# A change to a kernel

A Trainium2 kernel in raw Bass. Each change is traced through the code before it is run; then its result is given, and at the end why.

## The inputs

From the reference program:

~~~python
D_MODEL = 1024
BATCH = 1
SEQ = 256
DEPTH = 1
DEC_BATCH = 8
DEC_SEQ = 1
PAST_LEN = 2048
PAGE_SIZE = 128
D_MIX = D_MODEL
D_GMLP = D_MIX // 2
D_LRU = D_MIX - D_GMLP
GMLP_GROUPS = 4
GMLP_GROUP_DIM = D_GMLP // GMLP_GROUPS
CHUNK = 128
LRU_HEADS = 8
LRU_HEAD_DIM = D_LRU // LRU_HEADS
CONV_W = 4
LRU_C = 8.0
N_EXPERTS = 32
TOP_K = 4
D_FF_EXPERT = D_MODEL
SWIGLU_LIMIT = 7.0
SWIGLU_ALPHA = 1.702
PLE_DIM = 256
EPS = 1e-6
D_IN = 2 * D_GMLP + 2 * D_LRU
kernel_name = "hymba_gmlp_rglru_moe_decode_step"
F32 = jnp.float32
_drawn_inputs = setup_inputs
def setup_inputs(seed: int = 0) -> dict:
    key = jax.random.key(seed)
    ks = iter(jax.random.split(key, 40))
    nrm = lambda shape, s=1.0: jax.random.normal(next(ks), shape, F32) * s
    gain = lambda shape: 1.0 + nrm(shape, 0.05)
    u = jax.random.uniform(next(ks), (DEPTH, D_LRU), F32, 0.9, 0.999)
    s_root = u ** (1.0 / LRU_C)
    lam = jnp.log(s_root) - jnp.log1p(-s_root)
    return {
        "x_prompt": nrm((BATCH, SEQ, D_MODEL)),
        "x_sample": nrm((DEC_BATCH, DEC_SEQ, D_MODEL)),
        "state_conv": nrm((DEPTH, DEC_BATCH, CONV_W - 1, D_LRU)),
        "state_lru": nrm((DEPTH, DEC_BATCH, D_LRU), 0.5),
        "p_prompt": nrm((DEPTH, BATCH, SEQ, PLE_DIM)),
        "p_sample": nrm((DEPTH, DEC_BATCH, DEC_SEQ, PLE_DIM)),
        "g_mix": gain((DEPTH, D_MODEL)),
        "w_in": nrm((DEPTH, D_MODEL, D_IN), D_MODEL ** -0.5),
        "g_v": gain((DEPTH, D_GMLP)),
        "w_s": nrm((DEPTH, GMLP_GROUPS, CHUNK, CHUNK), 0.5 * CHUNK ** -0.5),
        "b_s": 1.0 + nrm((DEPTH, GMLP_GROUPS, CHUNK), 0.1),
        "conv_w": nrm((DEPTH, CONV_W, D_LRU), CONV_W ** -0.5),
        "conv_b": nrm((DEPTH, D_LRU), 0.01),
        "w_a": nrm((DEPTH, LRU_HEADS, LRU_HEAD_DIM, LRU_HEAD_DIM), LRU_HEAD_DIM ** -0.5),
        "b_a": nrm((DEPTH, LRU_HEADS, LRU_HEAD_DIM), 0.01),
        "w_x": nrm((DEPTH, LRU_HEADS, LRU_HEAD_DIM, LRU_HEAD_DIM), LRU_HEAD_DIM ** -0.5),
        "b_x": nrm((DEPTH, LRU_HEADS, LRU_HEAD_DIM), 0.01),
        "lam": lam,
        "g_oa": gain((DEPTH, D_GMLP)),
        "g_ob": gain((DEPTH, D_LRU)),
        "w_out": nrm((DEPTH, D_MIX, D_MODEL), D_MIX ** -0.5),
        "g_ffn": gain((DEPTH, D_MODEL)),
        "w_r": nrm((DEPTH, D_MODEL, N_EXPERTS), D_MODEL ** -0.5),
        "b_r": nrm((DEPTH, N_EXPERTS), 0.01),
        "w1": nrm((DEPTH, N_EXPERTS, D_MODEL, 2 * D_FF_EXPERT), D_MODEL ** -0.5),
        "b1": nrm((DEPTH, N_EXPERTS, 2 * D_FF_EXPERT), 0.01),
        "w2": nrm((DEPTH, N_EXPERTS, D_FF_EXPERT, D_MODEL), D_FF_EXPERT ** -0.5),
        "b2": nrm((DEPTH, N_EXPERTS, D_MODEL), 0.01),
        "g_ple": gain((DEPTH, D_MODEL)),
        "w_pg": nrm((DEPTH, D_MODEL, D_MODEL), D_MODEL ** -0.5),
        "b_pg": nrm((DEPTH, D_MODEL), 0.01),
        "w_pp": nrm((DEPTH, PLE_DIM, D_MODEL), PLE_DIM ** -0.5),
        "g_final": gain((D_MODEL,)),
    }
def setup_inputs(seed=0):
    import zlib
    import numpy as np
    out = dict(_drawn_inputs(seed))
    spreads = {}
    factors = {'b_a': 21.362,
     'b_x': 5.457,
     'b_r': 2.996,
     'b1': 8.0,
     'b2': 8.0,
     'g_ple': 8.0,
     'b_pg': 64.0}
    for name, (base, spread) in spreads.items():
        noise = np.random.default_rng([zlib.crc32(name.encode()), seed]).standard_normal(out[name].shape)
        drawn = base * np.exp(spread * noise) if base else spread * noise
        out[name] = __import__('jax').numpy.asarray(drawn.astype(out[name].dtype))
    for name, factor in factors.items():
        out[name] = (out[name] * factor).astype(out[name].dtype)
    return out
~~~

## The kernel

This version passes the check below. Parts that the changes do not touch are left out, as marked.

~~~python
from contextlib import ExitStack
import concourse.bass as bass
from concourse import mybir
ALU = mybir.AluOpType
ACT = mybir.ActivationFunctionType
AX = mybir.AxisListType
F32 = mybir.dt.float32
BF16 = mybir.dt.bfloat16
I32 = mybir.dt.int32
P = 128
VECTOR_ROWS = {"g_mix": (0, 8), "g_ffn": (8, 8), "g_ple": (16, 8), "conv_w": (24, 16), "conv_b": (40, 4),
               "lam": (44, 4), "b_a": (48, 4), "b_x": (52, 4), "g_oa": (56, 4), "g_ob": (60, 4)}
N_VECTOR_ROWS = 64
def decode_step(nc, a, out):
    SEQ, D = a["x_prompt"].shape[1:]
    NS = a["x_sample"].shape[0]
    DL = a["state_lru"].shape[2]
    NE, FF2 = a["w1"].shape[1], a["w1"].shape[3]
    FF = FF2 // 2
    PLE = a["w_pp"].shape[1]
    TAPS = a["conv_w"].shape[1]
    HEADS, HD = a["w_a"].shape[1], a["w_a"].shape[2]
    GROUPS = a["w_s"].shape[1]
# ... lines 24 to 27 left out
    T = SEQ + NS
    TILES = [(t, P) for t in range(SEQ // P)] + [(SEQ // P, NS)]
    NT = len(TILES)
    KD = D // P
    NB = DL // P
    HALF = 512
    assert D == 2 * HALF and FF == D and SEQ == 2 * P and GROUPS == NB and HD * 2 == P
    CAP = 64
    MAX_ROUNDS = -(-T // CAP)
    STEPS = NE * MAX_ROUNDS
    W1_SLOTS, W2_SLOTS = KD, FF // P // 2
# ... lines 39 to 45 stand in the diff
            return stack.enter_context(nc.sbuf_tensor(name, shape, dt))
        def sem(name):
            return ctx.enter_context(nc.semaphore(name))
        bank = [ctx.enter_context(nc.psum_tensor(f"bank{i}", [P, HALF], F32)) for i in range(8)]
        ring = sb("ring", [P, SLOTS, FF2])
        h = sb("h", [P, NT, D])
        hn = sb("hn", [P, NT, D])
        nT = sb("nT", [P, KD, T])
        b1_parts = sb("b1_parts", [P, FF2], BF16)
        ident = sb("ident", [P, P])
# ... lines 56 to 64 left out
        eps_col = sb("eps_col", [P, 1])
        sumsq = sb("sumsq", [P, NT])
        squares = sb("squares", [P, 2])
        rms = sb("rms", [P, NT])
        rstd = sb("rstd", [P, NT])
# ... lines 70 to 75 left out
        mix = ExitStack()
        NL = NE + TOP_K
        router_words = NT * (2 * NL + 5 * NE + NE // 2 + 8 + 2) + 8 + NT * PLE + PLE // P * T + 280 + 64
        lg = sb("lg", [P, NT, NL], stack=mix)
# ... lines 80 to 89 left out
        rounds = sb("rounds", [P, 8], stack=mix)
# ... lines 91 to 99 stand in the diff
        decay = sb("decay", [P, NB, T], stack=mix)
# ... lines 101 to 108 stand in the diff
        sums = sb("sums", [2 * NB, T], stack=mix)
# ... lines 110 to 117 left out
        wr = sb("wr", [P, KD, NE], stack=mix)
        br_row = sb("br_row", [P, NE], stack=mix)
# ... lines 120 to 125 stand in the diff
        pick = sb("pick", [P, NT, CAP], BF16, stack=moe)
        wpick = sb("wpick", [P, NT, 2 * CAP], stack=moe)
# ... lines 128 to 140 stand in the diff
        bpg = sb("bpg", [P, D], stack=moe)
        gfin = sb("gfin", [P, D], stack=moe)
        moe.close()
# ... lines 144 to 153 left out
        w_pp = ring[:, W1_SLOTS - 1, :].rearrange("p (k n) -> p k n", k=PLE // P)
# ... lines 155 to 163 left out
        router_in = sem("router_in")
# ... lines 165 to 171 left out
        stored = sem("stored")
# ... lines 173 to 177 left out
        turned = sem("turned")
# ... lines 179 to 184 stand in the diff
        rows_turned = sem("rows_turned")
        nT_dve = sem("nT_dve")
        nT_act = sem("nT_act")
# ... lines 188 to 218 left out
        yarstd_made = sem("yarstd_made")
        ya_ready = sem("ya_ready")
        b1_ready = sem("b1_ready")
# ... lines 222 to 227 left out
        picked_ready = sem("picked_ready")
# ... lines 229 to 234 stand in the diff
        moe_zeroed = sem("moe_zeroed")
# ... lines 236 to 248 left out
        wpick_turned = sem("wpick_turned")
        wpickT_ready = sem("wpickT_ready")
        y_ready = sem("y_ready")
        spread = sem("spread")
        h_added = sem("h_added")
# ... lines 254 to 258 left out
        pw_made = sem("pw_made")
        pw_ready = sem("pw_ready")
# ... lines 261 to 267 left out
        def vcol(name, k):
            return vecT[:, VECTOR_ROWS[name][0] + k:VECTOR_ROWS[name][0] + k + 1]
        def halves(n):
            return slice(n * HALF, (n + 1) * HALF)
        block = ctx.enter_context(nc.Block())
        @block.sync
        def _(sp):
            def load(dst, src, s, single_elements=False):
                sp.dma_start(dst, src, allow_slow_non_contiguous=single_elements).then_inc(s, 16)
# ... lines 277 to 283 left out
            for name, (r0, n) in VECTOR_ROWS.items():
                src = a[name][0]
                if name in ("b_a", "b_x"):
                    src = src.rearrange("(r q) j -> r (q j)", q=2)
                elif name == "conv_w":
                    src = src.rearrange("k (r j) -> (k r) j", j=P)
                else:
                    src = src.rearrange("(r j) -> r j", j=P)
# ... lines 292 to 297 left out
            for dst, name in ((wab, "w_a"), (wxb, "w_x")):
                src = a[name][0].rearrange("(b q) i j -> q i b j", q=2)
# ... lines 300 to 309 left out
            sp.wait_ge(rows_turned, KD)
# ... lines 311 to 317 left out
            def load_slot(j, e):
                if j < W1_SLOTS:
                    src = a["w1"][0][bass.ds(e, 1)][:, j * P:(j + 1) * P, :].rearrange("e p n -> p (e n)")
                    sp.dma_start(ring[:, j, :], src).then_inc(slot_in[j], 16)
                else:
                    m = j - W1_SLOTS
                    src = a["w2"][0][bass.ds(e, 1)][:, 2 * m * P:(2 * m + 2) * P, :].rearrange(
                        "e (q p) n -> p (e q) n", p=P)
                    sp.dma_start(ring[:, j, :].rearrange("p (q n) -> p q n", q=2), src).then_inc(slot_in[j], 16)
# ... lines 327 to 346 left out
            sp.wait_ge(h_added, NT)
            sp.wait_ge(stored, 16 * 6)
# ... lines 349 to 374 left out
            sp.wait_ge(stored, 16 * 12)
        @block.gpsimd
        def _(pool):
            pool_count = [0]
            def link(ins):
                pool_count[0] += 1
                ins.then_inc(pool_done, 1)
                pool.wait_ge(pool_done, pool_count[0])
# ... lines 383 to 396 left out
            link(pool.tensor_tensor(b1_rows, b1_rows, b1_parts[0:NE, :], ALU.subtract))
# ... lines 398 to 410 stand in the diff
            count = [0]
            def link(ins):
                count[0] += 1
                ins.then_inc(act_done, 1)
# ... lines 415 to 435 stand in the diff
            for blk in range(NB):
                z = bank[blk]
                act.wait_ge(z_made, blk + 1)
                act.activation(xpad[:, blk, 3:3 + SEQ], z[:, 0:SEQ], ACT.Copy).then_inc(z_taken, 1)
                act.activation(xpad[:, blk, 3 + SEQ:].rearrange("p (s k) -> p s k", k=4)[:, :, 3], z[:, SEQ:T],
                               ACT.Copy).then_inc(z_taken, 1)
            act.wait_ge(lam_abs_ready, 1)
            act.activation(lamt[:, 2, :], lamt[:, 1, :], ACT.Exp, scale=-1.0).then_inc(lam_exp_ready, 1)
            act.wait_ge(turned, 3)
            act.activation(wsT[:].rearrange("p g t -> p (g t)"), bank[7][:], ACT.Copy).then_inc(wsT_ready, 1)
# ... lines 446 to 449 left out
            def take_gate(dst, bias, first):
                for blk in range(NB):
                    act.wait_ge(gates_made, first + blk + 1)
# ... lines 453 to 468 left out
            act.activation(th[:], th[:], ACT.Sqrt).then_inc(mult_ready, 1)
# ... lines 470 to 474 left out
            act.activation(vss[:], vss[:], ACT.Sqrt, bias=eps_col[:], scale=1.0 / P).then_inc(vrms_ready, 1)
            take_gelu(yb, 2, (3,))
            act.wait_ge(news_turned, 1)
            act.activation(news_rows[:], bank[7][0:36, :], ACT.Copy).then_inc(news_taken, 1)
# ... lines 479 to 484 left out
            act.activation(sums[0:GROUPS, :], bank[4][0:GROUPS, 0:T], ACT.Sqrt, bias=eps_col[0:GROUPS, :],
                           scale=1.0 / P).then_inc(yarms_ready, 1)
# ... lines 487 to 528 stand in the diff
                act.wait_ge(gmin_ready, i + 1)
                act.activation(sig[:], gmin[:], ACT.Sigmoid, scale=ALPHA).then_inc(sig_ready, 1)
                act.wait_ge(act_turned, i + 1)
                act.activation(actT[:], bank[3][:], ACT.Copy).then_inc(actT_ready, 1)
                act.wait_ge(wpick_turned, i + 2)
                act.activation(wpickT[:], bank[0][:, 0:T], ACT.Copy).then_inc(wpickT_ready, 1)
                act.wait_ge(slots_free, (i + 1) * SLOTS)
                act.activation(y[:], bank[2][:], ACT.Copy).then_inc(y_ready, 1)
            for t in range(2):
                act.wait_ge(tail_turned, 2 * t + 2)
                for c in range(4):
                    act.activation(nT[:, 4 + c, t * P:(t + 1) * P], bank[3 + 4 * t][:, c * P:(c + 1) * P],
                                   ACT.Identity, scale=vcol("g_ple", 4 + c)).then_inc(tail_nT_act, 1)
            for t, rows in TILES:
                act.wait_ge(h_added, n * (2 * NT) + NT + 2 * t + 2)
                square_rows(t, rows, y_out[:, t, :])
            root_means()
            for i, t in enumerate(GATE_ORDER):
# ... lines 547 to 557 left out
                act.activation(rms[0:rows, t:t + 1], sumsq[0:rows, t:t + 1], ACT.Sqrt, bias=eps_col[0:rows, :],
                               scale=1.0 / D).then_inc(rms_ready, 1)
        @block.vector
        def _(dve):
            count = [0]
            def link(ins):
                count[0] += 1
                ins.then_inc(dve_done, 1)
                dve.wait_ge(dve_done, count[0])
            dve.memset(eps_col[:], EPS).then_inc(zeroed, 1)
            dve.memset(sumsq[:], 1.0).then_inc(zeroed, 1)
# ... lines 569 to 574 left out
            dve.scalar_tensor_tensor(out=junk, in0=h[:, 1, :], scalar=1.0, in1=h[:, 1, :], op0=ALU.mult,
                                     op1=ALU.mult, accum_out=sumsq[:, 1:2]).then_inc(square_mid, 1)
# ... lines 577 to 586 left out
            dve.memset(pos[:], -1.0)
# ... lines 588 to 605 stand in the diff
            dve.tensor_copy(pastT[:].rearrange("p b r -> p (b r)"), bank[1][:, 0:NB * 32]).then_inc(pastT_ready, 1)
            dve.wait_ge(pastT_ready, 1)
            sam = xpad[:, :, 3 + SEQ:].rearrange("p b (s k) -> p b s k", k=4)
# ... lines 609 to 681 left out
            dve.tensor_copy(news[:, :, 3 + 3 * NS:4 + 4 * NS], rg[:, :, SEQ - 1:T]).then_inc(news_ready, 1)
# ... lines 683 to 696 left out
            dve.reciprocal(sums[:], sums[:]).then_inc(ybrstd_ready, 1)
# ... lines 698 to 701 left out
            for g in range(GROUPS):
# ... lines 703 to 705 left out
                dve.tensor_tensor(xc[:, g, :], ya[:, g, :], ya[:, g, :], ALU.mult).then_inc(yasq_ready, 1)
# ... lines 707 to 710 left out
            dve.reciprocal(sums[0:GROUPS, :], sums[0:GROUPS, :]).then_inc(yarstd_ready, 1)
            for g in range(GROUPS):
# ... lines 713 to 719 stand in the diff
                        ins = dve.tensor_tensor(h[:, t, halves(m)], bank[MIX_BANKS[t] + m][:], h[:, t, halves(m)],
                                                ALU.add)
                else:
                    for q in range(2):
                        for m in range(2):
                            r0 = 32 * (2 * q + m)
                            ins = dve.tensor_tensor(h[0:NS, 2, halves(m)], bank[MIX_BANKS[t]][r0:r0 + NS, :],
                                                    h[0:NS, 2, halves(m)], ALU.add)
# ... lines 728 to 744 stand in the diff
            for t in range(NT):
                link(dve.max(top[:, t, :], lg[:, t, :]))
            dve.tensor_scalar(negmax[:], top[:, :, TOP_K], -1.0, None, ALU.mult).then_inc(negmax_ready, 1)
            for t in range(NT):
# ... lines 749 to 754 stand in the diff
            link(dve.reciprocal(exsum[:], exsum[:]))
# ... lines 756 to 761 stand in the diff
            dve.wait_ge(places_made, 1)
# ... lines 763 to 784 left out
            def make_xgT(step):
                dve.wait_ge(gathered, step + 1)
                dve.tensor_tensor(xgT[:], bank[3][:].rearrange("p (k s) -> p k s", k=KD),
                                  g_ffn_wide, ALU.mult).then_inc(xgT_ready, 1)
            g0 = VECTOR_ROWS["g_ffn"][0]
            g_ffn_wide = vecT[:, g0:g0 + KD].unsqueeze(2).to_broadcast([P, KD, CAP])
            make_places(0)
# ... lines 792 to 800 stand in the diff
            link(dve.memset(rounds[:, 6:7], 0.0))
            link(dve.tensor_scalar(rounds[:, 1:MAX_ROUNDS], rounds[:, 1:MAX_ROUNDS], rounds[:, 0:1], None, ALU.is_lt))
# ... lines 803 to 809 stand in the diff
            for r in range(1, MAX_ROUNDS):
                make_places(r)
            make_xgT(0)
            def add_tile(t, rows, first_bank, products, added):
                dve.wait_ge(spread, products)
                dve.wait_ge(h_added, added)
                for m in range(2):
                    src = bank[first_bank + m]
                    dve.tensor_tensor(h[0:rows, t, halves(m)], src[0:rows, :], h[0:rows, t, halves(m)], ALU.add
                                      ).then_inc(h_added, 1)
            def add_samples(first_bank, products, added):
                dve.wait_ge(spread, products)
                dve.wait_ge(h_added, added)
                for m in range(2):
                    dve.tensor_tensor(h[0:NS, 2, halves(m)], bank[first_bank][32 * m:32 * m + NS, :],
                                      h[0:NS, 2, halves(m)], ALU.add).then_inc(h_added, 1)
# ... lines 826 to 843 left out
            with dve.Fori(0, n) as i:
# ... lines 845 to 853 left out
                dve.tensor_scalar(gmin[:], bank[0][:], LIMIT, None, ALU.min).then_inc(gmin_ready, 1)
                dve.wait_ge(slots_free, i * SLOTS + W1_SLOTS)
                dve.tensor_scalar(uclip[:], bank[1][:], LIMIT, -LIMIT, ALU.min, ALU.max).then_inc(uclip_ready, 1)
# ... lines 857 to 862 left out
                dve.tensor_tensor(act_sb[:], gu[:], sig[:], ALU.mult).then_inc(act_ready, 1)
# ... lines 864 to 869 left out
            turned_to_nT(0)
# ... lines 871 to 877 stand in the diff
            for i, t in enumerate(GATE_ORDER):
                rows = TILES[t][1]
                for m in range(2):
                    dve.wait_ge(plegate_made, 2 * i + m + 1)
                    src = bank[GATE_BANKS[t] + m][:] if t < 2 else bank[GATE_BANKS[t]][32 * m:32 * m + NS, :]
# ... lines 883 to 892 left out
                for m in range(2):
                    dve.wait_ge(plegate_ready, 2 * i + m + 1)
                    link(dve.tensor_tensor(gate[0:rows, t, halves(m)], gate[0:rows, t, halves(m)],
                                           pw[0:rows, t, halves(m)], ALU.mult))
                    dve.tensor_tensor(h[0:rows, t, halves(m)], gate[0:rows, t, halves(m)], h[0:rows, t, halves(m)],
                                      ALU.add).then_inc(h_final, 1)
# ... lines 899 to 905 stand in the diff
                                             scalar=rstd[0:rows, t:t + 1], in1=gfin[0:rows, halves(m)], op0=ALU.mult,
# ... lines 907 to 931 stand in the diff
            ins.then_inc(turned, 1)
            def project(b):
# ... lines 934 to 943 stand in the diff
                    wait_nT(0, k)
                    ins = pe.matmul(bank[b % 4][:, 0:T], w_in[g][:, k, blk * P:(blk + 1) * P], nT[:, k, :],
                                    start=(k == 0), stop=(k == KD - 1))
                ins.then_inc(z_made, 1)
            def gates(w, first):
                for blk in range(NB):
# ... lines 950 to 952 left out
                    elif blk == NB - 1:
                        pe.wait_ge(wsT_ready, 1)
                    pe.matmul(bank[4 + blk][:, 0:T], w[:, blk, :], xc[:, blk, :], start=True, stop=True
# ... lines 956 to 962 stand in the diff
            ins.then_inc(turned, 1)
            project(NB)
            project(NB + 1)
# ... lines 966 to 979 left out
            project(2 * NB + 3)
            pe.wait_ge(news_ready, 1)
            for blk in range(NB):
# ... lines 983 to 1001 stand in the diff
                s = bank[4 + g]
                pe.wait_ge(yb_ready, g + 1)
                pe.matmul(s[:, 0:T], ident[0:GROUPS, g:g + 1].to_broadcast([GROUPS, P]), bs_rows[:], start=True,
                          stop=False, skip_group_check=True)
                for t in range(2):
                    pe.matmul(s[:, t * P:(t + 1) * P], vt[:, t, cols], wsT[:, g, :], start=False, stop=False,
# ... lines 1008 to 1014 stand in the diff
                    ins = pe.matmul(bank[MIX_BANKS[t] + m][:], src[:, t * P:(t + 1) * P], w_out[:, k, halves(m)],
                                    start=first, stop=last)
                return ins
# ... lines 1018 to 1025 left out
                return ins
            pe.wait_ge(wout_in, 16)
# ... lines 1028 to 1039 stand in the diff
                pe.matmul(bank[4 + g][:, 0:T], ident[0:GROUPS, g:g + 1].to_broadcast([GROUPS, P]),
                          sums[0:GROUPS, :], start=True, stop=True).then_inc(yarstd_made, 1)
# ... lines 1042 to 1058 left out
            small_tile(bank[MIX_BANKS[2]], lambda k: (ya[:, k, :] if k < NB else yb[:, k - NB, :])[:, SEQ:T], w_out,
                       KD).then_inc(mixed_made, 1)
            for g in range(GROUPS):
# ... lines 1062 to 1087 stand in the diff
            for t, rows in TILES:
                for s in range(t + 1):
                    rows_s = TILES[s][1]
# ... lines 1091 to 1096 left out
            ins.then_inc(places_made, 1)
# ... lines 1098 to 1108 stand in the diff
                pe.wait_ge(pick_ready, step + 1)
                for k in range(KD):
                    cols = slice(k * P, (k + 1) * P)
# ... lines 1112 to 1116 left out
                    if k == KD - 1 and added is not None:
                        pe.wait_ge(h_added, added)
# ... lines 1119 to 1127 left out
            def scatter_samples(first_bank):
                for m in range(2):
                    r = slice(CAP * m, CAP * (m + 1))
                    ins = pe.matmul(bank[first_bank][32 * m:32 * m + NS, :], wpickT[r, SEQ:T], y[r, :],
# ... lines 1132 to 1138 stand in the diff
            n = pe.value_load(n_steps[0:1, 0:1], min_val=NE, max_val=STEPS)
            pe.wait_ge(pw_ready, 2 * NT)
            pe.wait_ge(b2_in, 32)
            with pe.Fori(0, n) as i:
                pe.wait_ge(b1_pick_ready, i + 1)
                pe.wait_ge(wpickT_ready, i + 1)
# ... lines 1145 to 1163 left out
                pe.wait_ge(h_added, i * 2 * NT + NT)
# ... lines 1165 to 1177 left out
                ins.then_inc(wpick_turned, 1)
# ... lines 1179 to 1191 left out
            pe.wait_ge(wpickT_ready, n + 1)
            pe.wait_ge(h_added, n * 2 * NT + NT)
# ... lines 1194 to 1200 left out
            pe.wait_ge(h_added, n * 2 * NT + NT + 2)
# ... lines 1202 to 1205 left out
            for k in range(KD):
                pe.wait_ge(wpg_in[k // 2], 16)
                if k == 1:
                    pe.wait_ge(h_added, n * 2 * NT + NT + 4)
                    turn_four(1, 0, bank[6])
                    turn_four(1, 1, bank[7])
                elif k == 3:
                    pe.wait_ge(h_added, (n + 1) * 2 * NT + NT)
# ... lines 1214 to 1240 left out
    arrays, ins, outs = {}, {}, {}
# ... lines 1242 to 1244 left out
        ins[name] = nc.dram_tensor(f"in_{name}", x.shape, mybir.dt.from_np(x.dtype), kind="ExternalInput").ap()
# ... lines 1246 to 1264 left out
~~~

## The check

Each version is built for the chip and then run in the instruction-level simulator with its race detector on. The run must end, and the outputs must be finite and agree with the reference within bounds. A version can fail by a data race, a semaphore race, a deadlock, NaN or inf, wrong values, a read of memory that it has not written, or a refusal by the build. The simulator fills memory that was never written with NaN and refuses most reads of bytes that still belong to an earlier tile.

## Change 1, to the kernel above

~~~diff
--- before.py
+++ after.py
@@ -39,7 +39,11 @@
     SLOTS = W1_SLOTS + W2_SLOTS
     MIX_ORDER, MIX_BANKS = (0, 2, 1), (0, 2, 4)
     GATE_ORDER, GATE_BANKS = (0, 2, 1), (0, 2, 4)
-    TURN_BANKS = ((4, 5, 6, 7), (5, 6, 7, 0))
+    TURN_BANKS = ((4, 5, 6, 7, 2, 3, 0, 1), (5, 6, 7, 0, 1, 4, 2, 3))
+    ACT_CHUNKS, DVE_CHUNKS = ((1, 3, 5, 7), (4, 5, 7)), ((0, 2, 4, 6), (0, 1, 2, 3, 6))
+    LOGIT_BANKS = (5, 6, 7)
+    EMBED_BANKS = ((4, 0), (6, 7), (1, 1))
+    HN_COUNT = {0: 3, 2: 4, 1: 5}
     PARTS = 3
     with ExitStack() as ctx:
         def sb(name, shape, dt=F32, stack=ctx):
@@ -91,9 +95,9 @@
         p_rows = sb("p_rows", [P, NT, PLE], stack=mix)
         pT = sb("pT", [P, PLE // P, T], stack=mix)
         sb("rest_of_early", [P, 280], stack=mix)
-        xc = sb("xc", [P, NB, T], stack=mix)
         yb = sb("yb", [P, NB, T], stack=mix)
         ya = sb("ya", [P, NB, T], stack=mix)
+        xc = sb("xc", [P, NB, T], stack=mix)
         ug = sb("ug", [P, NB, T], stack=mix)
         rg = sb("rg", [P, NB, T], stack=mix)
         ig = sb("ig", [P, NB, T], stack=mix)
@@ -101,8 +105,8 @@
         th = sb("th", [P, NB, T], stack=mix)
         vt = sb("vt", [P, NT, DL], stack=mix)
         vss = sb("vss", [P, NT, GROUPS], stack=mix)
-        ws = sb("ws", [P, GROUPS, P], stack=mix)
-        wsT = sb("wsT", [P, GROUPS, P], stack=mix)
+        ws_both = sb("ws_both", [P, 2, GROUPS, P], stack=mix)
+        ws, wsT = ws_both[:, 0], ws_both[:, 1]
         w00 = sb("w00", [P, GROUPS], stack=mix)
         w00_diag = sb("w00_diag", [P, GROUPS, NS], stack=mix)
         bs_rows = sb("bs_rows", [GROUPS, T], stack=mix)
@@ -120,6 +124,14 @@
         mix.close()
         moe = ExitStack()
         sb("under_router", [P, router_words], stack=moe)
+        split1 = ExitStack()
+        rest1 = sb("rest1", [P, D], stack=split1)
+        split1.close()
+        gmin = sb("gmin", [P, HALF], stack=moe)
+        uclip = sb("uclip", [P, HALF], stack=moe)
+        sig = sb("sig", [P, HALF], stack=moe)
+        gu = sb("gu", [P, HALF], stack=moe)
+        sb("rest_of_ya", [P, 2 * NB * T - 4 * HALF], stack=moe)
         x_parts = sb("x_parts", [P, PARTS, 2, D], BF16, stack=moe)
         xs_parts = sb("xs_parts", [P, D], BF16, stack=moe)
         xs_mid = sb("xs_mid", [NS, D], BF16, stack=moe)
@@ -128,13 +140,10 @@
         wpickT = sb("wpickT", [P, T], stack=moe)
         b1_pick = sb("b1_pick", [P, CAP], BF16, stack=moe)
         xgT = sb("xgT", [P, KD, CAP], stack=moe)
-        split = ExitStack()
-        rest = sb("rest", [P, 2, D], stack=split)
-        split.close()
-        gmin = sb("gmin", [P, HALF], stack=moe)
-        uclip = sb("uclip", [P, HALF], stack=moe)
-        sig = sb("sig", [P, HALF], stack=moe)
-        gu = sb("gu", [P, HALF], stack=moe)
+        split0 = ExitStack()
+        rest0 = sb("rest0", [P, D], stack=split0)
+        split0.close()
+        rest = (rest0, rest1)
         act_sb = sb("act_sb", [P, HALF], stack=moe)
         actT = sb("actT", [P, HALF], stack=moe)
         pw = sb("pw", [P, NT, D], stack=moe)
@@ -179,6 +188,8 @@
         vecT_ready = sem("vecT_ready")
         pastT_ready = sem("pastT_ready")
         wsT_ready = sem("wsT_ready")
+        rstd_ready = sem("rstd_ready")
+        hn_act = sem("hn_act")
         square_mid = sem("square_mid")
         rms_ready = sem("rms_ready")
         hn_ready = sem("hn_ready")
@@ -229,6 +240,7 @@
         places_made = sem("places_made")
         steps_ready = sem("steps_ready")
         parts_h = sem("parts_h")
+        xs_h = sem("xs_h")
         parts_r = sem("parts_r")
         parts_ready = sem("parts_ready")
         xs_low_ready = sem("xs_low_ready")
@@ -398,13 +410,13 @@
             link(pool.tensor_copy(b1_mid, b1_rows))
             pool.tensor_copy(b1_parts[NE:2 * NE, :], b1_mid)
             pool.tensor_tensor(b1_parts[2 * NE:3 * NE, :], b1_rows, b1_mid, ALU.subtract).then_inc(b1_ready, 1)
+            pool.wait_ge(stored, 16 * 6)
             for t in range(2):
-                pool.wait_ge(parts_h, t + 1)
-                pool.tensor_tensor(rest[:, t, :], hn[:, t, :], x_parts[:, 0, t, :], ALU.subtract
+                pool.wait_ge(parts_h, 2 * t + 1)
+                pool.tensor_tensor(rest[t][:], hn[:, t, :], x_parts[:, 0, t, :], ALU.subtract
                                    ).then_inc(parts_r, 1)
-            for t in range(2):
-                pool.wait_ge(parts_h, 3 + t + 1)
-                pool.tensor_tensor(x_parts[:, 2, t, :], rest[:, t, :], x_parts[:, 1, t, :], ALU.subtract
+                pool.wait_ge(parts_h, 2 * t + 2)
+                pool.tensor_tensor(x_parts[:, 2, t, :], rest[t][:], x_parts[:, 1, t, :], ALU.subtract
                                    ).then_inc(parts_ready, 1)
         @block.scalar
         def _(act):
@@ -415,21 +427,26 @@
                 act.wait_ge(act_done, count[0])
             def square_rows(t, rows, junk):
                 link(act.activation(junk[0:rows, :], h[0:rows, t, :], ACT.Square, accum_out=sumsq[0:rows, t:t + 1]))
-            def root_means():
-                act.activation(rms[:], sumsq[:], ACT.Sqrt, bias=eps_col[:], scale=1.0 / D).then_inc(rms_ready, 1)
+            def root_means(first=0, last=NT, step=1):
+                tiles = slice(first, last, step)
+                act.activation(rms[:, tiles], sumsq[:, tiles], ACT.Sqrt, bias=eps_col[:], scale=1.0 / D
+                               ).then_inc(rms_ready, 1)
             def take_nT(stage, gain, banks):
-                for k in range(1, KD, 2):
+                for k in ACT_CHUNKS[stage]:
                     act.wait_ge(rows_turned, stage * KD + k + 1)
-                    act.activation(nT[:, k, :], bank[banks[k % 4]][:, 0:T], ACT.Identity,
+                    act.activation(nT[:, k, :], bank[banks[k]][:, 0:T], ACT.Identity,
                                    scale=vcol(gain, k)).then_inc(nT_act, 1)
             junk0 = ug[:].rearrange("p b t -> p (b t)")[:, 0:D]
-            junk1 = th[:].rearrange("p b t -> p (b t)")[:, 0:D]
+            junk1 = ws_both[:].rearrange("p q g t -> p (q g t)")
             act.wait_ge(zeroed, 2)
+            link(act.activation(rms[0:1, 0:1], eps_col[0:1, :], ACT.Sqrt))
             for t, rows in (TILES[0], TILES[2]):
                 act.wait_ge(x_in[t], 16)
                 square_rows(t, rows, junk0)
             act.wait_ge(square_mid, 1)
             root_means()
+            act.wait_ge(rstd_ready, 1)
+            act.activation(hn[:, 1, :], h[:, 1, :], ACT.Copy, scale=rstd[:, 1:2]).then_inc(hn_act, 1)
             act.wait_ge(vecT_ready, 1)
             take_nT(0, "g_mix", TURN_BANKS[0])
             act.wait_ge(zeroed, 5)
@@ -487,42 +504,44 @@
             for k in range(PLE // P):
                 act.wait_ge(p_turned, k + 1)
                 act.activation(pT[:, k, :], bank[2 + k][:, 0:T], ACT.Copy).then_inc(pT_ready, 1)
-            act.wait_ge(yarstd_made, GROUPS)
+            act.wait_ge(stored, 16 * 6)
             for i, t in enumerate(MIX_ORDER[:2]):
                 act.wait_ge(h_added, i + 1)
                 square_rows(t, TILES[t][1], junk1)
-            take_nT(1, "g_ffn", TURN_BANKS[1])
-            square_rows(MIX_ORDER[2], P, junk1)
-            root_means()
-            act.wait_ge(b1_ready, 1)
+            root_means(0, NT, 2)
             def high_part(t, rows):
-                act.wait_ge(hn_ready, NT + t + 1)
+                act.wait_ge(hn_ready, HN_COUNT[t])
                 act.activation(x_parts[0:rows, 0, t, :] if t < 2 else xs_parts[0:rows, :], hn[0:rows, t, :], ACT.Copy
-                               ).then_inc(parts_h, 1)
+                               ).then_inc(parts_h if t < 2 else xs_h, 1)
+            def middle_part(t):
+                act.wait_ge(parts_r, t + 1)
+                act.activation(x_parts[:, 1, t, :], rest[t][:], ACT.Copy).then_inc(parts_h, 1)
             act.wait_ge(moe_zeroed, 1)
             high_part(0, P)
+            act.wait_ge(h_added, NT)
+            square_rows(1, P, junk1)
+            root_means(1, 2)
+            take_nT(1, "g_ffn", TURN_BANKS[1])
+            middle_part(0)
             high_part(1, P)
-            high_part(2, NS)
             act.wait_ge(negmax_ready, 1)
             for t in range(NT):
                 act.activation(ex[:, t, :], lg[:, t, 0:NE], ACT.Exp, bias=negmax[:, t:t + 1]).then_inc(ex_ready, 1)
+            high_part(2, NS)
+            middle_part(1)
+            act.wait_ge(xs_low_ready, 1)
+            act.activation(xs_mid[:], hn[0:NS, 2, :], ACT.Copy).then_inc(xs_h, 1)
+            act.wait_ge(xs_h, 2)
+            act.activation(xs_parts[32:32 + NS, :], xs_mid[:], ACT.Copy).then_inc(xs_h, 1)
+            act.wait_ge(wpick_turned, 1)
+            act.activation(wpickT[:], bank[5][:, 0:T], ACT.Copy).then_inc(wpickT_ready, 1)
             for t in range(2):
-                act.wait_ge(parts_r, t + 1)
-                act.activation(x_parts[:, 1, t, :], rest[:, t, :], ACT.Copy).then_inc(parts_h, 1)
-            act.wait_ge(xs_low_ready, 1)
-            act.activation(xs_mid[:], hn[0:NS, 2, :], ACT.Copy).then_inc(parts_h, 1)
-            act.wait_ge(parts_h, 6)
-            act.activation(xs_parts[32:32 + NS, :], xs_mid[:], ACT.Copy).then_inc(parts_h, 1)
-            act.wait_ge(wpick_turned, 1)
-            act.activation(wpickT[:], bank[0][:, 0:T], ACT.Copy).then_inc(wpickT_ready, 1)
-            act.wait_ge(stored, 16 * 6)
-            for t in range(2):
                 for m in range(2):
                     act.wait_ge(pw_made, t + 1)
-                    act.activation(pw[:, t, halves(m)], bank[4 + 2 * t + m][:], ACT.Copy).then_inc(pw_ready, 1)
+                    act.activation(pw[:, t, halves(m)], bank[EMBED_BANKS[t][m]][:], ACT.Copy).then_inc(pw_ready, 1)
             for m in range(2):
                 act.wait_ge(pw_made, NT)
-                act.activation(pw[0:NS, 2, halves(m)], bank[1][32 * m:32 * m + NS, :], ACT.Copy).then_inc(pw_ready, 1)
+                act.activation(pw[0:NS, 2, halves(m)], bank[EMBED_BANKS[2][m]][32 * m:32 * m + NS, :], ACT.Copy).then_inc(pw_ready, 1)
             act.wait_ge(steps_ready, 1)
             n = act.value_load(n_steps[0:1, 0:1], min_val=NE, max_val=STEPS)
             with act.Fori(0, n) as i:
@@ -588,18 +607,20 @@
             link(dve.memset(share[:], 0.0))
             dve.wait_ge(turned, 1)
             dve.tensor_copy(vecT[:], bank[0][:, 0:N_VECTOR_ROWS]).then_inc(vecT_ready, 1)
-            def norm_rows():
-                for t, rows in TILES:
+            def norm_rows(tiles):
+                for t in tiles:
+                    rows = TILES[t][1]
                     dve.tensor_scalar(hn[0:rows, t, :], h[0:rows, t, :], rstd[0:rows, t:t + 1], None, ALU.mult
                                       ).then_inc(hn_ready, 1)
             def take_nT(stage, gain, banks):
-                for k in range(0, KD, 2):
+                for k in DVE_CHUNKS[stage]:
                     dve.wait_ge(rows_turned, stage * KD + k + 1)
-                    dve.tensor_scalar(nT[:, k, :], bank[banks[k % 4]][:, 0:T], vcol(gain, k), None, ALU.mult
+                    dve.tensor_scalar(nT[:, k, :], bank[banks[k]][:, 0:T], vcol(gain, k), None, ALU.mult
                                       ).then_inc(nT_dve, 1)
             dve.wait_ge(rms_ready, 1)
-            link(dve.reciprocal(rstd[:], rms[:]))
-            norm_rows()
+            dve.reciprocal(rstd[:], rms[:]).then_inc(rstd_ready, 1)
+            dve.wait_ge(rstd_ready, 1)
+            norm_rows((0, 2))
             dve.wait_ge(vecT_ready, 1)
             take_nT(0, "g_mix", TURN_BANKS[0])
             dve.wait_ge(turned, 2)
@@ -713,7 +734,14 @@
                 dve.wait_ge(yarstd_made, g + 1)
                 dve.scalar_tensor_tensor(out=ya[:, g, :], in0=ya[:, g, :], scalar=vcol("g_oa", g),
                                          in1=bank[4 + g][:, 0:T], op0=ALU.mult, op1=ALU.mult).then_inc(ya_ready, 1)
+            dve.memset(xs_parts[:], 0.0).then_inc(moe_zeroed, 1)
+            dve.memset(wpick[:], 0.0)
             for i, t in enumerate(MIX_ORDER):
+                if i == 2:
+                    dve.wait_ge(rms_ready, 2)
+                    link(dve.reciprocal(rstd[:, 0:NT:2], rms[:, 0:NT:2]))
+                    dve.wait_ge(b1_ready, 1)
+                    norm_rows((0, 2))
                 dve.wait_ge(mixed_made, i + 1)
                 if t < 2:
                     for m in range(2):
@@ -728,17 +756,13 @@
                             if q == 0:
                                 link(ins)
                 ins.then_inc(h_added, 1)
-            dve.memset(xs_parts[:], 0.0).then_inc(moe_zeroed, 1)
-            dve.memset(wpick[:], 0.0)
             take_nT(1, "g_ffn", TURN_BANKS[1])
-            dve.wait_ge(rms_ready, 2)
-            link(dve.reciprocal(rstd[:], rms[:]))
-            dve.wait_ge(b1_ready, 1)
-            norm_rows()
+            dve.wait_ge(rms_ready, 3)
+            link(dve.reciprocal(rstd[:, 1:2], rms[:, 1:2]))
             dve.wait_ge(logits_made, 1)
             dve.wait_ge(router_in, 32)
             for t, rows in TILES:
-                ins = dve.scalar_tensor_tensor(out=lg[0:rows, t, 0:NE], in0=bank[1 + t][0:rows, 0:NE],
+                ins = dve.scalar_tensor_tensor(out=lg[0:rows, t, 0:NE], in0=bank[LOGIT_BANKS[t]][0:rows, 0:NE],
                                                scalar=rstd[0:rows, t:t + 1], in1=br_row[0:rows, :], op0=ALU.mult,
                                                op1=ALU.add)
             link(ins)
@@ -749,6 +773,7 @@
                 link(dve.match_replace(left[:, t, :], top[:, t, :], lg[:, t, :], -3.0e38))
             link(dve.tensor_tensor(picked[:], left[:, :, 0:NE], lg[:, :, 0:NE], ALU.is_lt))
             dve.tensor_copy(picked_b[:], picked[:]).then_inc(picked_ready, 1)
+            norm_rows((1,))
             dve.wait_ge(ex_ready, NT)
             link(dve.tensor_tensor(cw[:], ex[:], picked[:], ALU.mult))
             link(dve.tensor_reduce(exsum[:], cw[:], AX.X, ALU.add))
@@ -756,6 +781,9 @@
             for t in range(NT):
                 ins = dve.tensor_scalar(cw[:, t, :], cw[:, t, :], exsum[:, t:t + 1], None, ALU.mult)
             link(ins)
+            dve.wait_ge(xs_h, 1)
+            dve.tensor_tensor(hn[0:NS, 2, :], hn[0:NS, 2, :], xs_parts[0:NS, :], ALU.subtract
+                              ).then_inc(xs_low_ready, 1)
             for m in range(2):
                 ins = dve.tensor_copy(wpick[:, :, CAP * m:CAP * m + NE], cw[:])
             ins.then_inc(wpick_ready, 1)
@@ -792,9 +820,6 @@
             dve.wait_ge(consts, 3)
             make_pick(0)
             make_b1_pick(0)
-            dve.wait_ge(parts_h, 3)
-            dve.tensor_tensor(hn[0:NS, 2, :], hn[0:NS, 2, :], xs_parts[0:NS, :], ALU.subtract
-                              ).then_inc(xs_low_ready, 1)
             link(dve.tensor_reduce(rounds[:, 0:1], bank[2][:, 3 * NE:4 * NE], AX.X, ALU.max))
             for r in range(1, MAX_ROUNDS):
                 dve.memset(rounds[:, r:r + 1], float(CAP * r))
@@ -803,7 +828,7 @@
             link(dve.tensor_reduce(rounds[:, 6:7], rounds[:, 1:MAX_ROUNDS], AX.X, ALU.add))
             dve.tensor_scalar(n_steps[:, 0:1], rounds[:, 6:7], float(NE), float(NE), ALU.mult, ALU.add)
             dve.tensor_scalar(n_steps[:, 1:2], rounds[:, 6:7], float(NE), None, ALU.mult).then_inc(steps_ready, 1)
-            dve.wait_ge(parts_h, 6)
+            dve.wait_ge(xs_h, 3)
             dve.wait_ge(xs_low_ready, 1)
             dve.tensor_tensor(xs_parts[64:64 + NS, :], hn[0:NS, 2, :], xs_mid[:], ALU.subtract
                               ).then_inc(xs_low_ready, 1)
@@ -871,7 +896,7 @@
             add_tile(1, P, 6, n * NT + 2, n * 2 * NT + NT + 2)
             add_samples(4, n * NT + 3, n * 2 * NT + NT + 4)
             turned_to_nT(1)
-            dve.wait_ge(rms_ready, 3)
+            dve.wait_ge(rms_ready, 4)
             link(dve.reciprocal(rstd[:], rms[:]))
             dve.wait_ge(rows_in, 32)
             dve.wait_ge(pw_ready, 2 * NT)
@@ -899,7 +924,7 @@
                 dve.wait_ge(squares_ready, 2 * i + 2)
                 dve.tensor_tensor(sumsq[0:rows, t:t + 1], squares[0:rows, 0:1], squares[0:rows, 1:2], ALU.add
                                   ).then_inc(sumsq_ready, 1)
-                dve.wait_ge(rms_ready, 3 + i + 1)
+                dve.wait_ge(rms_ready, 4 + i + 1)
                 link(dve.reciprocal(rstd[0:rows, t:t + 1], rms[0:rows, t:t + 1]))
                 for m in range(2):
                     dve.scalar_tensor_tensor(out=y_out[0:rows, t, halves(m)], in0=h[0:rows, t, halves(m)],
@@ -907,25 +932,30 @@
                                              op1=ALU.mult).then_inc(y_final, 1)
         @block.tensor
         def _(pe):
-            def turn_tile(src, k, t, rows, banks):
-                return pe.transpose(bank[banks[k % 4]][:, t * P:t * P + rows], src[0:rows, t, k * P:(k + 1) * P],
-                                    ident[0:rows, 0:rows])
-            def turn_chunk(src, stage, k, tiles):
-                if k >= 4:
-                    pe.wait_ge(nT_act if k % 2 else nT_dve, stage * (KD // 2) + (k - 4) // 2 + 1)
+            def turn(src, stage, k, tiles):
                 for t in tiles:
-                    ins = turn_tile(src, k, t, TILES[t][1], TURN_BANKS[stage])
-                ins.then_inc(rows_turned, 1)
+                    rows = TILES[t][1]
+                    ins = pe.transpose(bank[TURN_BANKS[stage][k]][:, t * P:t * P + rows],
+                                       src[0:rows, t, k * P:(k + 1) * P], ident[0:rows, 0:rows])
+                return ins
             def wait_nT(stage, k):
-                pe.wait_ge(nT_act if k % 2 else nT_dve, stage * (KD // 2) + k // 2 + 1)
+                if k in ACT_CHUNKS[stage]:
+                    pe.wait_ge(nT_act, len(ACT_CHUNKS[0]) * stage + ACT_CHUNKS[stage].index(k) + 1)
+                else:
+                    pe.wait_ge(nT_dve, len(DVE_CHUNKS[0]) * stage + DVE_CHUNKS[stage].index(k) + 1)
             pe.wait_ge(consts, 1)
             pe.wait_ge(vec_in, 16 * len(VECTOR_ROWS))
             pe.transpose(bank[0][:, 0:N_VECTOR_ROWS], vrows[:], ident[0:N_VECTOR_ROWS, 0:N_VECTOR_ROWS]
                          ).then_inc(turned, 1)
-            pe.wait_ge(hn_ready, NT)
+            pe.wait_ge(hn_ready, 2)
+            for k in range(4):
+                turn(hn, 0, k, (0, 2))
+            pe.wait_ge(hn_act, 1)
+            pe.wait_ge(vecT_ready, 1)
             for k in range(KD):
-                turn_chunk(hn, 0, k, range(NT))
+                turn(hn, 0, k, (1,) if k < 4 else range(NT)).then_inc(rows_turned, 1)
             pe.wait_ge(past_in, 32)
+            wait_nT(0, TURN_BANKS[0].index(1))
             for blk in range(NB):
                 ins = pe.transpose(bank[1][:, blk * 32:(blk + 1) * 32], past[:, blk * P:(blk + 1) * P],
                                    ident[0:32, 0:32])
@@ -934,10 +964,10 @@
                 g, blk = b // NB, b % NB
                 if b >= 4:
                     pe.wait_ge(z_taken, 2 * (b - 3))
-                elif b == 0:
-                    pe.wait_ge(vecT_ready, 1)
                 elif b == 1:
                     pe.wait_ge(pastT_ready, 1)
+                if b < 4:
+                    wait_nT(0, TURN_BANKS[0].index(b))
                 for k in range(KD):
                     if blk == 0 and k % (KD // 2) == 0 and k // (KD // 2) < len(win_in[g]):
                         pe.wait_ge(win_in[g][k // (KD // 2)], 16)
@@ -956,7 +986,6 @@
                               ).then_inc(gates_made, 1)
             for b in range(NB):
                 project(b)
-            pe.wait_ge(nT_act, KD // 2)
             pe.wait_ge(consts, 3 + GROUPS)
             for g in range(GROUPS):
                 ins = pe.transpose(bank[7][:, g * P:(g + 1) * P], ws[:, g, :], ident[:])
@@ -983,19 +1012,20 @@
                 ins = pe.transpose(bank[7][0:36, blk * P:(blk + 1) * P], news[:, blk, :], ident[:])
             ins.then_inc(news_turned, 1)
             project(3 * NB)
+            project(3 * NB + 1)
             pe.wait_ge(ybsq_ready, 1)
             pe.wait_ge(news_taken, 1)
             for blk in range(NB):
                 ins = pe.matmul(bank[7][0:2 * NB, 0:T], head_sum[:, blk, :], ig[:, blk, :], start=(blk == 0),
                                 stop=(blk == NB - 1))
             ins.then_inc(ybss_made, 1)
-            project(3 * NB + 1)
+            project(3 * NB + 2)
             pe.wait_ge(ybrstd_ready, 1)
             pe.wait_ge(vt_ready, NT)
             for blk in range(NB):
                 pe.matmul(bank[4 + blk][:, 0:T],
                           head_back[:, blk * P:(blk + 1) * P], sums[:], start=True, stop=True).then_inc(ybrstd_made, 1)
-            project(3 * NB + 2)
+            project(3 * NB + 3)
             pe.wait_ge(bs_ready, 1)
             for g in range(GROUPS):
                 cols = slice(g * P, (g + 1) * P)
@@ -1008,7 +1038,6 @@
                               skip_group_check=True)
                 pe.matmul(s[:, SEQ:T], vt[0:NS, 2, cols], w00_diag[0:NS, g, :], start=False, stop=True,
                           skip_group_check=True).then_inc(s_made, 1)
-            project(3 * NB + 3)
             def mixed(t, k, first, last):
                 src = ya[:, k, :] if k < NB else yb[:, k - NB, :]
                 for m in range(2):
@@ -1028,12 +1057,12 @@
             pe.wait_ge(z_taken, 2 * (3 * NB + 2))
             mixed(0, NB, True, False)
             mixed(0, NB + 1, False, False)
+            mixed(0, NB + 2, False, False)
             pe.wait_ge(yasq_ready, GROUPS)
             for g in range(GROUPS):
                 ins = pe.matmul(bank[4][0:GROUPS, 0:T], group_sum[:, g, :], xc[:, g, :], start=(g == 0),
                                 stop=(g == GROUPS - 1))
             ins.then_inc(yass_made, 1)
-            mixed(0, NB + 2, False, False)
             mixed(0, NB + 3, False, False)
             pe.wait_ge(yarstd_ready, 1)
             for g in range(GROUPS):
@@ -1062,26 +1091,30 @@
                 ins = mixed(1, g, False, g == GROUPS - 1)
             ins.then_inc(mixed_made, 1)
             pe.wait_ge(h_added, 2)
-            for k in range(4):
-                for t in MIX_ORDER[:2]:
-                    turn_tile(h, k, t, TILES[t][1], TURN_BANKS[1])
+            for k in range(6):
+                turn(h, 1, k, MIX_ORDER[:2])
             pe.wait_ge(h_added, NT)
             for k in range(KD):
-                turn_chunk(h, 1, k, MIX_ORDER[2:] if k < 4 else MIX_ORDER)
+                turn(h, 1, k, MIX_ORDER[2:] if k < 6 else MIX_ORDER).then_inc(rows_turned, 1)
             pe.wait_ge(router_in, 32)
             for k in range(KD):
                 wait_nT(1, k)
+                if k == 0:
+                    for b in LOGIT_BANKS:
+                        wait_nT(1, TURN_BANKS[1].index(b))
                 for t, rows in TILES:
-                    ins = pe.matmul(bank[1 + t][0:rows, 0:NE], nT[:, k, t * P:t * P + rows], wr[:, k, :],
+                    ins = pe.matmul(bank[LOGIT_BANKS[t]][0:rows, 0:NE], nT[:, k, t * P:t * P + rows], wr[:, k, :],
                                     start=(k == 0), stop=(k == KD - 1))
             ins.then_inc(logits_made, 1)
             pe.wait_ge(wpp_in, 16)
             def embed(t):
                 for k in range(PLE // P):
                     for m in range(2):
-                        ins = pe.matmul(bank[4 + 2 * t + m][:], pT[:, k, t * P:(t + 1) * P], w_pp[:, k, halves(m)],
+                        ins = pe.matmul(bank[EMBED_BANKS[t][m]][:], pT[:, k, t * P:(t + 1) * P], w_pp[:, k, halves(m)],
                                         start=(k == 0), stop=(k == PLE // P - 1))
                 ins.then_inc(pw_made, 1)
+            wait_nT(1, KD - 1)
+            wait_nT(1, KD - 2)
             embed(0)
             pe.wait_ge(picked_ready, 1)
             pe.wait_ge(consts, 2)
@@ -1098,11 +1131,11 @@
             embed(1)
             pe.wait_ge(wpick_ready, 1)
             for t, rows in TILES:
-                ins = pe.transpose(bank[0][:, t * P:t * P + rows], wpick[0:rows, t, :], ident[0:rows, 0:rows])
+                ins = pe.transpose(bank[5][:, t * P:t * P + rows], wpick[0:rows, t, :], ident[0:rows, 0:rows])
             ins.then_inc(wpick_turned, 1)
             for k in range(PLE // P):
                 for m in range(2):
-                    ins = pe.matmul(bank[1][32 * m:32 * m + NS, :], pT[:, k, SEQ:T], w_pp[:, k, halves(m)],
+                    ins = pe.matmul(bank[EMBED_BANKS[2][m]][32 * m:32 * m + NS, :], pT[:, k, SEQ:T], w_pp[:, k, halves(m)],
                                     start=(k == 0), stop=(k == PLE // P - 1), skip_group_check=True)
             ins.then_inc(pw_made, 1)
             def gather(step, added=None):
@@ -1132,7 +1165,8 @@
                                     start=True, stop=True)
                 ins.then_inc(spread, 1)
             pe.wait_ge(parts_ready, 2)
-            pe.wait_ge(parts_h, 7)
+            pe.wait_ge(parts_h, 4)
+            pe.wait_ge(xs_h, 3)
             pe.wait_ge(xs_low_ready, 2)
             gather(0)
             pe.wait_ge(steps_ready, 1)
~~~

### Trace

1. Hunks in order.
- Constants: TURN_BANKS become 8-long; ACT_CHUNKS, DVE_CHUNKS, LOGIT_BANKS, EMBED_BANKS and HN_COUNT are new.
- Mix layout: xc moves behind yb and ya; ws and wsT become views of ws_both.
- Moe layout: rest1/gmin/uclip/sig/gu lie under yb+ya; rest0 lies where act_sb and actT come later.
- Semaphores: rstd_ready, hn_act and xs_h are new.
- Pool: waits on stored, then does both steps of tile 0 before those of tile 1.
- ACT: new table warm-up, hn tile 1, junk1 in ws_both, split root_means, reordered parts, wpickT from bank 5, new pw banks.
- DVE: norm_rows(tiles), chunk lists, memsets moved earlier, tiles 0 and 2 normalized inside the mix loop, xs low part moved, rms_ready counts 3, 4, 4+i+1.
- PE: turn(), new wait_nT, bank guards, projects reordered, logits/embed/wpick banks, new part waits.

2. Stage 0 rows. DVE norm_rows((0,2)) gives hn_ready 2; PE turns k=0..3 of tiles 0 and 2 into banks 4..7, with no increment. ACT waits rstd_ready 1 and writes hn[:,1,:], hn_act 1. PE then adds tile 1 for k<4 and all tiles for k=4..7 in banks 2,3,0,1. Is bank 0 still being read for vecT? `pe.wait_ge(vecT_ready, 1)` precedes the loop. All 264 columns are written before each rows_turned.

3. Copy with `scale=rstd[:, 1:2]` is a new form. The Trainium skill says an ACTIVATE takes scale as an immediate or a [128,1] pointer. It mentions special operand handling for Copy without a ban on pointer scale. The warm-up Sqrt reads eps_col after zeroed 2 and is linked before rms is rewritten. A small doubt remains about the builder's rule for Copy.

4. wait_nT numbers. Stage 0 ACT chunks 1,3,5,7 need 1..4; DVE 0,2,4,6 need 1..4. Stage 1 ACT 4,5,7 need 5,6,7; DVE 0,1,2,3,6 need 5..9. Producers count 4+3 and 4+5, in list order. The past transpose in bank 1 waits for chunk 7 (nT_act 4). project(0) waits chunk 6, project(1) chunk 7 and pastT_ready, project(2) chunk 4, project(3) chunk 5. The removed `pe.wait_ge(nT_act, KD // 2)` before bank 7 is covered, since project(0) waits every chunk.

5. Project reorder. project(13) waits z_taken 20, project(14) 22, project(15) 24. Could project(15), now before the s loop, block? It needs block 11 taken; ACT runs `take_gelu(yb, 2, (3,))` before news_taken, which PE has already awaited. Bank 3 holds block 11 until then. mixed(0, NB+2) moved earlier reads yb block 2; the s loop has waited yb_ready 4. Its banks 0 and 1 are freed by z_taken 28.

6. Layout in words after the router region, T=264: yb 0..1056, ya ..2112, xc ..3168, ug ..4224, rg ..5280, ig ..6336, decay ..7392, th ..8448, vt ..9984, vss ..9996, ws_both ..11024. Moe: rest1 0..1024; four 512-word buffers to 2048; filler 2112-2048=64; x_parts 2112..5184; xs_parts ..5696; xs_mid ..6208; pick ..6304; wpick ..6688; wpickT ..6952; b1_pick ..6984; xgT ..7496; rest0 ..8520 (later act_sb, actT); pw ..11592. Slack in router_words only shifts moe upward. Moe growth is 64 words, 256 bytes.

7. Early moe writes while PE still reads ya and yb for tile 1. x_parts starts at 2112, past ya. High part 0 lies in xc, last read by the yass matmul, before mixed_made 1 and h_added 1. The xs_parts and wpick memsets (5184..5696, 6304..6688) hit rg, ig and decay. PE read ig for ybss, finished before yarstd_made, which DVE has awaited. The printed rg reader is DVE itself. rest0 touches th and the start of vt; PE's s matmuls precede h_added 1, and Pool waits stored 96. rest1 lies over yb: Pool writes it at parts_h 3, after hn_ready 5, after logits_made, so PE has left yb. None of these is unordered.

8. junk1 is ws_both, 2*4*128=1024 words = D. The yarstd_made wait is gone, but h_added 1 follows the wsT matmuls on PE, and matmuls complete in program order. pw later covers it, written by ACT after linked squares.

9. Can the stored wait deadlock? DVE at i==2 waits rms_ready 2; ACT for that waits stored 96 and h_added 2. SP's printed lines wait h_added 3 and then stored 96, so the stores are issued before h_added 3. Their own lines are left out; no printed dependence closes a cycle. b1_ready comes from Pool before its stored wait.

10. DVE i==2 writes rms-derived rstd columns 0 and 2, then hn 0 and 2 after b1_ready: hn_ready 3, 4. Tile 1 gives 5, matching HN_COUNT. Unwritten rows of tile 2 in sumsq hold the memset 1.0. Root means: ACT 1, 2, 3, tail 4, then 5..7; DVE waits 1, 2, 3, 4, 4+i+1. These agree.

11. Parts chain. parts_h: high 0 →1, middle 0 →2 (after parts_r 1), high 1 →3, middle 1 →4 (after parts_r 2). Pool waits 1, 2, 3, 4 in turn. ACT's high 1 needs hn_ready 5, which DVE issues before its ex_ready wait, and ACT issues take_nT(1) before it, so the logits can finish. xs_h: high 2 →1, xs_mid 2, copy 3. DVE subtracts at xs_h 1 (xs_low 1), and ACT reads hn after xs_low 1. DVE's second waits xs_h 3; PE waits 4, 3, 2. wpick_ready comes after DVE's xs_h wait, and ACT supplies high 2 before asking for wpick_turned. No cycle.

12. Stage 1 banks. After h_added 2, tile 0's banks 0,1 and tile 2's bank 4 are free; k=0..5 use 5,6,7,0,1,4 while DVE may read 2,3 for tile 1. Chunks 6,7 use 2,3 only after h_added 3. Logits in 5,6,7 wait chunks 0,1,2. embed(0) in 4 and 0 follows chunks 5 and 3, both waited in the logit loop. embed(1) in 6,7 overwrites logits, but picked_ready proves DVE has read them. The bank 5 transpose follows wpick_ready. The third embed stays in bank 1, whose chunk 4 is taken. The step loop waits pw_ready 6 and wpickT_ready 1 before reusing banks. The printed places result sits in bank 2, whose chunk 6 was waited; the places matmul lines are left out.

13. Weighing: every printed count, bank and overlay closes. The riskiest access is the early write of x_parts and rest0 during tile 1's mix; it closes by the xc reorder, h_added and `pool.wait_ge(stored, 16 * 6)`. Residual doubt lies in the pointer scale on Copy and in left-out waits. The forecast is a pass.

Verdict before the run: it passes the check (chance of passing: 82 in 100).

### Result

The version passed the check.

## Why change 1 passed

A near version failed with a data race:

~~~text
PsumBankConflict: PSUM bank conflict (core 0): DVE READ(bank5) and the earlier PE WRITE(bank5) both use PSUM bank 5, partitions 0-31, and nothing orders them: the earlier instruction is PE instruction #323 and engine DVE is only synchronized with PE instructions through #319.
Prior Instruction I-1849 :  PE Matmult out=[dt.float32@bank5_set:[[512, 128], [1, 512]]] in=[dt.float32@ring_set+15872:[[24576, 128], [1, 512]], dt.float32@pT_set+264:[[528, 128], [1, 128]]] start_tensor_calc=False stop_tensor_calc=True tile_size=(128, 128) tile_position=(0, 0)  update:S[pw_made]++1
[cut]
~~~

From that version to this one:

~~~diff
--- before.py
+++ after.py
@@ -43,4 +43,5 @@
     ACT_CHUNKS, DVE_CHUNKS = ((1, 3, 5, 7), (4, 5, 7)), ((0, 2, 4, 6), (0, 1, 2, 3, 6))
     LOGIT_BANKS = (5, 6, 7)
+    EMBED_BANKS = ((4, 0), (6, 7), (1, 1))
     HN_COUNT = {0: 3, 2: 4, 1: 5}
     PARTS = 3
@@ -534,12 +535,12 @@
             act.activation(xs_parts[32:32 + NS, :], xs_mid[:], ACT.Copy).then_inc(xs_h, 1)
             act.wait_ge(wpick_turned, 1)
-            act.activation(wpickT[:], bank[0][:, 0:T], ACT.Copy).then_inc(wpickT_ready, 1)
+            act.activation(wpickT[:], bank[5][:, 0:T], ACT.Copy).then_inc(wpickT_ready, 1)
             for t in range(2):
                 for m in range(2):
                     act.wait_ge(pw_made, t + 1)
-                    act.activation(pw[:, t, halves(m)], bank[4 + 2 * t + m][:], ACT.Copy).then_inc(pw_ready, 1)
+                    act.activation(pw[:, t, halves(m)], bank[EMBED_BANKS[t][m]][:], ACT.Copy).then_inc(pw_ready, 1)
             for m in range(2):
                 act.wait_ge(pw_made, NT)
-                act.activation(pw[0:NS, 2, halves(m)], bank[1][32 * m:32 * m + NS, :], ACT.Copy).then_inc(pw_ready, 1)
+                act.activation(pw[0:NS, 2, halves(m)], bank[EMBED_BANKS[2][m]][32 * m:32 * m + NS, :], ACT.Copy).then_inc(pw_ready, 1)
             act.wait_ge(steps_ready, 1)
             n = act.value_load(n_steps[0:1, 0:1], min_val=NE, max_val=STEPS)
@@ -1110,5 +1111,5 @@
                 for k in range(PLE // P):
                     for m in range(2):
-                        ins = pe.matmul(bank[4 + 2 * t + m][:], pT[:, k, t * P:(t + 1) * P], w_pp[:, k, halves(m)],
+                        ins = pe.matmul(bank[EMBED_BANKS[t][m]][:], pT[:, k, t * P:(t + 1) * P], w_pp[:, k, halves(m)],
                                         start=(k == 0), stop=(k == PLE // P - 1))
                 ins.then_inc(pw_made, 1)
@@ -1131,9 +1132,9 @@
             pe.wait_ge(wpick_ready, 1)
             for t, rows in TILES:
-                ins = pe.transpose(bank[0][:, t * P:t * P + rows], wpick[0:rows, t, :], ident[0:rows, 0:rows])
+                ins = pe.transpose(bank[5][:, t * P:t * P + rows], wpick[0:rows, t, :], ident[0:rows, 0:rows])
             ins.then_inc(wpick_turned, 1)
             for k in range(PLE // P):
                 for m in range(2):
-                    ins = pe.matmul(bank[1][32 * m:32 * m + NS, :], pT[:, k, SEQ:T], w_pp[:, k, halves(m)],
+                    ins = pe.matmul(bank[EMBED_BANKS[2][m]][32 * m:32 * m + NS, :], pT[:, k, SEQ:T], w_pp[:, k, halves(m)],
                                     start=(k == 0), stop=(k == PLE // P - 1), skip_group_check=True)
             ins.then_inc(pw_made, 1)
~~~

The easiest place to break is `embed(0)`. PE issues it after `logits_made` but before `pe.wait_ge(picked_ready, 1)`, while DVE may still be reading logits from `LOGIT_BANKS = (5, 6, 7)`.

`EMBED_BANKS = ((4, 0), (6, 7), (1, 1))` keeps it right. Tile 0 writes only banks 4 and 0, whose chunks 5 and 3 were taken under `wait_nT(1, k)` in the logit loop. Tile 1 writes logit banks 6 and 7, but only after `picked_ready`, which DVE issues after its linked logit reads.

The near version wrote `bank[4 + 2 * t + m]`, so t=0, m=1 gave bank 5. Its message names that write: bank5, `pT_set+264` (k=1), `update:S[pw_made]++1`. The message does not print the DVE instruction, but its numbers fix it: `embed(0)` issues four matmuls and #323 is the last, so #319 is the last logit matmul, the one behind `logits_made`. The DVE read of bank 5 that follows that wait is the tile 0 logit read, `bank[LOGIT_BANKS[t]][0:rows, 0:NE]`. The rule is in the message and also in the Trainium skill's PSUM page: two engines may not touch one bank and quadrant unordered.

Moving tile 0's second half to bank 0 also forces the `wpick` transpose out of bank 0. ACT may not have copied `pw` yet, and it takes `wpickT` first. Bank 5 is free there because `wpick_ready` follows the logit reads. The kernel before change 1 kept logits in `bank[1 + t]`, apart from the embeds of tiles 0 and 1 in banks 4 to 7.

The trace in hindsight. The forecast was right. Step 12 decided it: it placed `embed(0)` in banks 4 and 0, the logits in 5, 6 and 7, and closed `embed(1)` with `picked_ready`. It did not say why bank 5 must stay out of `embed(0)`. The simulator pass settles step 3's doubt about a pointer scale on Copy for the build and simulator only. It also settles the missing cycle in step 9, which rested on left-out store lines. Step 6's offsets assume the left-out early tiles fit `router_words`, and step 12 left the places matmul unseen; no race was reported in either. Chip behaviour is not run.

To carry over. When PSUM results move to other banks, list every write that PE issues between the producer's signal and the reader's completion signal, and check that none lands in a bank still being read.
